# A change to a kernel

A Trainium2 kernel in raw Bass. Each change is traced through the code before it is run; then its result is given, and at the end why.

## The inputs

From the reference program:

~~~python
D_MODEL = 1024
BATCH = 1
SEQ = 256
DEPTH = 2
CHUNK = 64
Q_BLOCK = 128
N_A_LAYERS = DEPTH // 2
N_B_LAYERS = DEPTH - N_A_LAYERS
CONV_WIDTH = 31
D_FF = 4 * D_MODEL
N_HEADS = 8
QK_NOPE_DIM = 128
QK_ROPE_DIM = 64
QK_HEAD_DIM = QK_NOPE_DIM + QK_ROPE_DIM
V_HEAD_DIM = 128
Q_LORA_RANK = 384
KV_LORA_RANK = 256
ROPE_BASE = 10000.0
RMS_EPS = 1e-6
LN_EPS = 1e-5
HEAD_DIM = 64
ROPE_DIM = HEAD_DIM // 4
ROPE_THETA = 500000.0
N_FOX_HEADS = 8
N_DSA_HEADS = 8
N_MOBA_HEADS = D_MODEL // HEAD_DIM
DSA_KV_RANK = 128
DSA_NOPE_DIM = HEAD_DIM - ROPE_DIM
DSA_V_DIM = HEAD_DIM
N_IDX_HEADS = 4
IDX_DIM = 64
DSA_TOPK_MAX = 256
MOBA_BLOCK = 256
MOBA_TOPB_MAX = 3
D_FF_2 = 2816
CONV_WIDTH_2 = 3
MOBA_Q_CHUNK = 16
EPS = 1e-6
N_EVEN = (DEPTH + 1) // 2
N_ODD = DEPTH // 2
FOX_WIDTH = N_FOX_HEADS * HEAD_DIM
DSA_WIDTH = N_DSA_HEADS * HEAD_DIM
EVEN_IN_DIM = sum(EVEN_SIZES)
ODD_IN_DIM = 3 * N_MOBA_HEADS * HEAD_DIM
_drawn_inputs = setup_inputs
def setup_inputs(seed=0):
    out = dict(first_inputs(seed))
    for name, value in second_inputs(seed + 1).items():
        if name != "x":
            out[name + "_2"] = value
    return out
def setup_inputs(seed=0):
    import zlib
    import numpy as np
    out = dict(_drawn_inputs(seed))
    spreads = {}
    factors = {'conv_b_pw1': 2.865,
     'conv_ln_b': 2.749,
     'mla_q_norm_g': 3.315,
     'attn_norm_2': 8.0,
     'ffn_norm_2': 8.0,
     'final_norm_2': 2.91,
     'b_fox_f_2': 5.232,
     'g_ckv_2': 8.0,
     'w_uk_2': 2.951,
     'conv_b_2': 8.0}
    for name, (base, spread) in spreads.items():
        noise = np.random.default_rng([zlib.crc32(name.encode()), seed]).standard_normal(out[name].shape)
        drawn = base * np.exp(spread * noise) if base else spread * noise
        out[name] = __import__('jax').numpy.asarray(drawn.astype(out[name].dtype))
    for name, factor in factors.items():
        out[name] = (out[name] * factor).astype(out[name].dtype)
    return out
~~~

## The kernel

This version passes the check below. Parts that the changes do not touch are left out, as marked.

~~~python
from contextlib import ExitStack
import numpy as np
import concourse.bass as bass
from concourse import mybir
P = 128
D = 1024
T = 256
DC = D // P
TT = T // P
D_FF = 4096
FC = D_FF // P
D_FF2 = 2816
GC = D_FF2 // P
TAPS = 31
# ... lines 15 to 19 left out
U_RING = 4
# ... lines 21 to 24 left out
NOPE, ROPE = 128, 64
Q_RANK, KV_RANK = 384, 256
MOBA_HEADS = 16
HD = 64
ROPE2 = 16
IDX_HEADS = 4
TOPK = T // 4
CHUNK = 64
UNIT = 4096
HALF = UNIT // 2
SW = 256.0
SX = 4.0
SF = 1.0
INV = 1.0 / (SW * SX)
# ... lines 39 to 43 left out
RING = 4
# ... lines 45 to 79 left out
SPAN = P + T
# ... lines 81 to 85 left out
STREAM = [("pw1", 4), ("pw2", 2), ("ff1_0", 8), ("ff2_0", 8), ("kv", 1), ("dq", 1), ("ukv", 1), ("uq", 2),
# ... lines 87 to 90 left out
for _name, _n in STREAM:
# ... lines 92 to 94 left out
USED = {2 * FIRST["kv"] + 1: 3 * D - HALF, 2 * FIRST["dq"] + 1: 3 * D - HALF, 2 * FIRST["uq"]: 5 * Q_RANK,
        2 * FIRST["uq"] + 1: 5 * Q_RANK, 2 * FIRST["uq"] + 2: 2 * Q_RANK, 2 * FIRST["uq"] + 3: 1,
        2 * FIRST["even"] + 10: D, 2 * FIRST["even"] + 11: 1}
QUARTER = HALF // 4
SPREAD = {"mla": (1, 2 * FIRST["uq"] + 5, 2)}
def spread(kind, step, last):
# ... lines 101 to 108 stand in the diff
           ("b_cv_1", GC), ("b_fox", HEADS), ("w_uk2", 4 * P), ("w_uv2", HEADS * HD)]
VCOL = {}
VCOLS = 0
for _name, _n in VECTORS:
    VCOL[_name] = VCOLS
    VCOLS += _n
CONSTANTS = [("copies", CPART * PACK), ("ones", P), ("ident", P), ("rms_eps", 1), ("input_eps", 1), ("ln_eps", 1), ("mla_mask", SPAN),
             ("causal", SPAN), ("swap", P), ("swap2", P), ("cos", T), ("sin", T), ("upto", TT * T), ("pick", HEADS), ("freq2", 1), ("sign2", 1),
             ("keep", 1), ("key_rows", 2), ("query_rows", 2)]
CCOL = {}
CCOLS = 0
for _name, _n in CONSTANTS:
    CCOL[_name] = CCOLS
# ... lines 122 to 126 left out
NORM_AT = {}
NORM_CHUNKS = dict(NORMS)
for _i, (_name, _n) in enumerate(NORMS):
    NORM_AT[_name] = _i
def _starts(names):
    at, found = 0, {}
    for name in names:
# ... lines 134 to 143 stand in the diff
ADDED_AT = {_name: (DC - 1) * _i for _i, _name in enumerate(ADDED)}
BY_TOKEN = ("mix_pre_0", "layer_norm", "mix_post_0", "ffn_post_0", "mix_post_1", "ffn_post_1", "attn_0",
            "g_ckv", "attn_1", "final")
SUM_BANK = {"layer_norm": 4, "attn_0": 4}
COLUMN = {"g_ckv": 4}
SPLIT_AT = _starts(["mix_pre_0", "layer_norm", "ffn_pre_0", "mix_pre_1", "kv_norm", "q_norm", "ffn_pre_1", "attn_0",
                    "ffn2_0", "attn_1", "ffn2_1"])
def constants():
# ... lines 152 to 166 left out
    half = ROPE // 2
# ... lines 168 to 197 left out
def conformer_mla_fox_dsa_moba_kernel(nc, w_stream, vec_dram, const_dram, x_dram, pos_dram, out_dram):
    with ExitStack() as ctx:
        def sb(name, shape, dt=F32):
            return ctx.enter_context(nc.sbuf_tensor(name, shape, dt))
        def sem(name):
            return ctx.enter_context(nc.semaphore(name))
        staged = sb("staged", [P, 2, UNIT])
        w_hi = sb("w_hi", [P, 2, UNIT], F16)
        w_lo = sb("w_lo", [P, 2, UNIT], F16)
        vec = sb("vec", [P, VCOLS])
        cst = sb("cst", [P, CCOLS])
        h = sb("h", [P, DC, T])
        m = sb("m", [P, DC, T])
        sq = sb("sq", [P, DC, T])
        xn = sb("xn", [P, DC, T])
        x_hi = sb("x_hi", [P, DC, T], F16)
        x_lo = sb("x_lo", [P, DC, T], F16)
# ... lines 215 to 220 left out
        tmp = sb("tmp", [P, 4, T])
# ... lines 222 to 224 left out
        posi = sb("posi", [P, T], I32)
        scores = sb("scores", [P, 2, SPAN])
        probs = sb("probs", [P, 3, SPAN])
# ... lines 228 to 233 left out
        unused = sb("unused", [P, 1])
# ... lines 235 to 238 left out
        decay_k = sb("decay_k", [P, T])
# ... lines 240 to 243 left out
        LATE_SCALE = stat[:, 2, :]
# ... lines 245 to 249 left out
        glu_parts = probs[:].rearrange("p b n -> p (b n)").bitcast(F16).rearrange("p (b h t) -> p b h t", b=U_RING, h=2)
# ... lines 251 to 258 left out
        early = [[b.rearrange("p c t -> p (c t)") for b in parts]
                 for parts in ((x_hi[:], x_lo[:]), (f_hi[:, DC:2 * DC], f_hi[:, 2 * DC:3 * DC]))]
        EARLY = {2 * FIRST[f"up_{layer}"] + e: early[e] for layer in range(2) for e in range(2)}
        ps = ctx.enter_context(nc.psum_tensor("ps", [P, 8, 512], F32))
        STAT = ps[:, 7, 0:T]
        SPREAD_SCALE = ps[:, 6, 0:T]
        def v(name, i=0, n=1):
            return vec[:, VCOL[name] + i:VCOL[name] + i + n]
# ... lines 267 to 277 stand in the diff
        squared = sem("squared")
        m_squared = sem("m_squared")
# ... lines 280 to 286 stand in the diff
        u_lo_ready = sem("u_lo_ready")
        u_shifted = [sem(f"u_shifted_{b}") for b in range(U_RING)]
# ... lines 289 to 291 left out
        inverted = sem("inverted")
# ... lines 293 to 297 left out
        late_ready = sem("late_ready")
# ... lines 299 to 301 left out
        x_hi_ready = sem("x_hi_ready")
        x_lo_ready = sem("x_lo_ready")
        act_step = sem("act_step")
        dve_step = sem("dve_step")
        h_ready = {n: sem(f"h_ready_{n}") for n in ("mix_0", "ffn_0", "mix_1", "ffn_1", "oute", "down_0",
                                                   "outo", "down_1")}
        product = {n: sem(f"{n}_product") for n, _ in STREAM}
        drained = {n: sem(f"{n}_drained") for n, _ in STREAM if n not in h_ready}
        u_product = [sem(f"u_{i}_product") for i in range(2)]
        u_drained = [sem(f"u_{i}_drained") for i in range(2)]
        for n in ("oute", "outo", "down_0", "down_1"):
            drained[n] = h_ready[n]
# ... lines 314 to 319 stand in the diff
        ln_squared = sem("ln_squared")
        ln_rooted = sem("ln_rooted")
# ... lines 322 to 327 left out
        g_silu = [sem(f"g_silu_{i}") for i in range(2)]
        p_hi_ready = [sem(f"p_hi_ready_{i}") for i in range(2)]
# ... lines 330 to 336 stand in the diff
        m_scaled = sem("m_scaled")
        forget_sum = sem("forget_sum")
# ... lines 339 to 369 left out
        KINDS = {
            "mla": dict(heads=HEADS, latent=HEADS, terms=mla_terms, mask=lambda hd: k("mla_mask"), pair=False,
                        scale=float(NOPE + ROPE) ** -0.5, v=lambda hd, t: val[:, t, P * hd:P * hd + P]),
# ... lines 373 to 396 left out
        def even_place(n):
            return {0: (qT, 8), 1: (qT, 9), 2: (qT, 10), 3: (qT, 11), 4: (kT, 4), 5: (qT, 0), 6: (kT, 0), 7: (qT, 1),
                    8: (kT, 1), 9: (qT, 2), 12: (kT, 2), 13: (qT, 4), 14: (qT, 5), 15: (qT, 6), 18: (qT, 7), 19: (qT, 3),
# ... lines 400 to 426 stand in the diff
                    sp.dma_start(staged[:, u % 2:u % 2 + 1, 0:columns],
                                 w_stream[bass.ds(i * 2 + u, 1), :, 0:columns].rearrange("u p n -> p u n")).then_inc(
                        landed[u % 2], 16)
                with sp.Fori(0, (end - first) // 2) as i:
# ... lines 431 to 434 left out
            def write_glu(c):
                sp.wait_ge(u_lo_ready, c + 1)
                sp.dma_start(u_rows[c], glu_parts[:, c % U_RING, :, :].rearrange("p h t -> p (h t)")).then_inc(
                    u_written[c % 2], 16)
            def spread_glu(c):
                sp.wait_ge(u_written[c % 2], 16 * (c // 2 + 1))
                if c >= U_RING:
                    sp.wait_ge(conv_product, c - U_RING + 1)
                by_group = u_rows[c].rearrange("(r c) n -> c r n", r=PACK)
                for j in range(PACK):
                    sp.dma_start(shifted[c % U_RING].rearrange("p r h t -> p r (h t)")[CPART * j:CPART * j + CPART, :,
                                                                                       0:U_ROW - PACK],
                                 by_group[:, :, j:j + U_ROW - PACK]).then_inc(u_shifted[c % U_RING], 16)
            def early_unit(u):
                sp.wait_ge(lo_split, 2 * u - 2)
                sp.dma_start(staged[:, u % 2, :], w_stream[u]).then_inc(landed[u % 2], 16)
# ... lines 451 to 453 left out
            for c in range(DC):
                if c in (1, 3):
                    early_unit(4 + c // 2)
                if c + 1 < DC:
                    write_glu(c + 1)
# ... lines 459 to 464 stand in the diff
                stream(at, down, UNIT)
                at = down + dict(STREAM)[f"down_{layer}"]
                stream(down, at, D_FF2)
            for c in range(DC):
                sp.wait_ge(out_written, c + 1)
                sp.dma_start(out_dram[:, c, :], xn[:, c, :]).then_inc(stored, 16)
            sp.wait_ge(stored, 16 * DC)
        @block.tensor
        def _(pe):
            def weights(s, o, n):
                return w_hi[:, s, o:o + n], w_lo[:, s, o:o + n]
            def features(out, s, o, kc, xh, xl, fresh=None, home=None):
                for c in range(kc):
                    if fresh:
                        fresh(c)
                    at = slice(o + P * c, o + P * c + P)
                    wh, wl = (home[0][:, at], home[1][:, at]) if home else weights(s, o + P * c, P)
                    pe.matmul(out, wh, xh[:, c, :], start=(c == 0), stop=False)
                    pe.matmul(out, wh, xl[:, c, :], start=False, stop=False)
                    last = pe.matmul(out, wl, xh[:, c, :], start=False, stop=(c == kc - 1))
                return last
# ... lines 486 to 494 left out
            def together(name, n, xh, xl, fresh):
                arrived(2 * FIRST[name] + (n - 1) // 2)
                for c in range(DC):
                    fresh(c)
                    part(name, FIRST[name] % 2, 0, n, DC, xh, xl, c)
# ... lines 500 to 515 left out
            def normed(name):
                def fresh(c):
                    pe.wait_ge(x_lo_ready, SPLIT_AT[name] + c + 1)
                return fresh
# ... lines 520 to 523 left out
            def spread_scale(name, ready, value):
                pe.wait_ge(ready, value)
                o = COLUMN.get(name, 0) + TT
                for t in range(TT):
                    last = pe.matmul(ps[:, 6, P * t:P * t + P], root_col[:, o + t:o + t + 1].to_broadcast([P, P]), k("ident"),
                                     start=True, stop=True)
                last.then_inc(scale_spread, 1)
            def sums(name):
                i = NORM_AT[name]
                n = NORM_CHUNKS[name]
                if i:
                    pe.wait_ge(rooted, i)
                if name in LATE_ADDED:
                    pe.wait_ge(pool_added, (DC - 1) * (LATE_ADDED.index(name) + 1))
                    if name in BY_TOKEN:
                        by_token(6, stat[:, 4, :], True, True).then_inc(summed, 1)
                        return
                    pe.matmul(STAT, k("ones"), stat[:, 4, :], start=True, stop=True).then_inc(summed, 1)
                    return
                if name in ADDED_AT:
                    pe.wait_ge(m_added, ADDED_AT[name] + n - 1)
                    by_token(6, stat[:, 3, :], True, False)
                    if name in POSTS:
                        pe.wait_ge(last_squared, POSTS.index(name) + 1)
                    else:
                        pe.wait_ge(m_squared, ADDED_AT[name] + n)
                    by_token(6, sq[:, 1, :], False, True).then_inc(summed, 1)
                    return
                for c in range(n):
                    pe.wait_ge(squared, SQUARE_AT[name] + c + 1)
                    if name in BY_TOKEN:
                        last = by_token(6, sq[:, c, :], c == 0, c == n - 1)
                    else:
                        last = pe.matmul(STAT, k("ones"), sq[:, c, :], start=(c == 0), stop=(c == n - 1))
                last.then_inc(summed, 1)
# ... lines 559 to 579 left out
            def keep_warm(n, b=5):
                for _ in range(n):
                    pe.matmul(ps[:, b, 0:T], decay_k[:, 0:P], decay_k[:], start=True, stop=True)
# ... lines 583 to 603 left out
            def attention(kind, start=0, stop=None, behind=None):
# ... lines 605 to 608 left out
                for i in range(start, length(kind) + BEHIND_LAG[kind] if behind else stop or length(kind)):
# ... lines 610 to 632 left out
                    if 0 <= hd < H:
# ... lines 634 to 636 left out
                            pe.wait_ge(s["o_lo"], z + c - 1)
                        o = ps[:, (7, 3)[c % 2], 0:T]
# ... lines 639 to 664 stand in the diff
                for q in range(PACKS):
                    at = slice(PACK * q, PACK * q + T)
# ... lines 667 to 671 left out
            def mean(c):
                pe.wait_ge(conv_ready, c + 1)
# ... lines 674 to 680 stand in the diff
            for c in range(DC - CONV_LAG, DC):
                conv_chunk(c)
# ... lines 683 to 878 left out
            def even_slot(n):
                up_at, scores_at, turn_at, out_at, latent_at = (1, 3, 5, 3, 5) if n < EVEN_ITEMS else (2, 1, 3, 2, 1)
                def fresh(c):
# ... lines 882 to 887 left out
                    if n == 5 and c == 2:
                        pe.wait_ge(drained["even"], 4)
                        for t in range(TT):
                            last = pe.transpose(ps[:, 3, 32 * t:32 * t + 32], gate_rows[:, P * t:P * t + P],
                                                cst[32:64, CCOL["ident"] + 32:CCOL["ident"] + 64])
                        last.then_inc(gates_turned, 1)
                    if n in (5, 6) and c == 5:
                        pe.wait_ge(turned, ROPE_AT["even"] + 3)
# ... lines 896 to 902 stand in the diff
                    if n == 8 and c == 4:
                        pe.wait_ge(scaled, SCALE_AT["g_ckv"] + 1)
# ... lines 905 to 1055 left out
            for n in range(ODD_ITEMS):
                group, r, half = odd_item(n)
# ... lines 1058 to 1066 left out
                last.then_inc(product["odd"], 1)
# ... lines 1068 to 1082 left out
            sums("final")
            spread_scale("final", inverted, NORM_AT["final"] + 1)
        @block.scalar
# ... lines 1086 to 1097 stand in the diff
                    act.activation(EARLY[g][0], staged[:, g // 2 % 2, o:o + HALF], ACT.Copy, scale=SW).then_inc(hi_split, 1)
                elif g < HALVES:
                    hi(g, g // 2 % 2, 16 * (g // 4 + (g > 0)), USED.get(g, HALF))
            def quarter(g, q):
                o = HALF * (g % 2) + QUARTER * q
                act.wait_ge(landed[g // 2 % 2], 16 * (g // 4 + 1))
                ins = act.activation(w_hi[:, g // 2 % 2, o:o + QUARTER], staged[:, g // 2 % 2, o:o + QUARTER], ACT.Copy,
                                     scale=SW)
                if q == 3:
                    ins.then_inc(hi_split, 1)
            def squares(name, src, ready):
                for c in range(NORM_CHUNKS[name]):
                    ready(c)
                    act.activation(sq[:, c, :], src[:, c, :], ACT.Square).then_inc(squared, 1)
            def root(name):
                late = name in LATE
                act.wait_ge(summed, NORM_AT[name] + 1)
# ... lines 1115 to 1119 left out
                act.activation(dst, src, ACT.Sqrt, bias=k("input_eps" if late else "rms_eps"),
                               scale=(INV ** -2 if late else 1.0) / (P * NORM_CHUNKS[name])).then_inc(rooted, 1)
# ... lines 1122 to 1125 left out
            def begin(name, dst, ready, i, c, ahead=0):
                act.wait_ge(ready, i * 2 + (c + 1 + ahead))
                at = bass.ds(i * 2 + c, 1)
                act.activation(dst[:, at, :], h[:, at, :], ACT.Copy,
                               scale=vec[:, bass.ds(i * 2 + (VCOL["kv_in" if name == "mix_pre_1" else name] + c), 1)]
# ... lines 1131 to 1134 left out
            def root_next():
                act.activation(unused[:], k("rms_eps"), ACT.Sqrt)
            def his(name, dst, first=0, end=None):
                base = SCALE_AT[name]
                for c in range(first, end or NORM_CHUNKS[name]):
                    act.wait_ge(scaled, base + c + 1)
                    act.activation(dst[:, c, :], xn[:, c, :], ACT.Copy, scale=SX).then_inc(x_hi_ready, 1)
# ... lines 1142 to 1156 left out
            def attention(kind, start=0, stop=None):
                spec, s, z = KINDS[kind], A[kind], EARLIER[kind]
                H, latent = spec["heads"], spec["latent"]
                for i in range(start, stop or length(kind)):
# ... lines 1161 to 1171 left out
                    if 0 <= hd < H:
# ... lines 1173 to 1175 left out
                        act.activation(probsT[:, hd % 2, :], ps[:, (6, 2)[hd % 2], 0:SPAN], ACT.Copy).then_inc(
                            s["probsT"], 1)
                    for c, b, hd in ended(kind, i):
                        act.wait_ge(s["out"], z + hd + 1)
# ... lines 1180 to 1211 stand in the diff
                    conv_out(j - CONV_LAG - 1)
            for c in range(DC - CONV_LAG - 1, DC):
                conv_out(c)
            for c in range(DC):
                act.wait_ge(ln_centred, c + 1)
                act.activation(sq[:, c, :], conv[:, c, :], ACT.Square).then_inc(ln_squared, 1)
            act.wait_ge(ln_summed, 2)
            act.activation(root_col[:, 0:TT], ps[:, 4:4 + TT, 0], ACT.Sqrt, bias=k("ln_eps"), scale=1.0 / D).then_inc(ln_rooted, 1)
            for c in range(DC + 1):
                if c < DC:
                    act.wait_ge(ln_scaled, c + 1)
                    act.activation(xn[:, c, :], xn[:, c, :], ACT.Silu, bias=v("ln_b", c), scale=v("ln_g", c)).then_inc(
                        act_step, 1)
                if c:
                    act.wait_ge(act_step, c)
                    act.activation(x_hi[:, c - 1, :], xn[:, c - 1, :], ACT.Copy, scale=SX).then_inc(x_hi_ready, 1)
# ... lines 1228 to 1231 left out
            def mlp(layer):
# ... lines 1233 to 1237 left out
                def hidden_chunk(i, n):
                    r = tmp[:, n % 2:n % 2 + 1, :]
                    if n % 2 == 1:
                        act.wait_ge(product[one], i * 8 + (n + 1))
# ... lines 1242 to 1245 left out
                    act.activation(tmp[:, 2 + n % 2:3 + n % 2, :], r, ACT.Square)
                    act.activation(f_hi[:, bass.ds(i * 8 + n, 1), :], r, ACT.Square, scale=SF ** 0.5).then_inc(
                        f_hi_ready[layer], 1)
                for n in range(8):
                    hidden_chunk(0, n)
                with act.Fori(1, dict(STREAM)[one] // 2) as i:
# ... lines 1252 to 1258 stand in the diff
                def unit(i, s):
                    act.wait_ge(product[two], i * 2 + (s + 1))
# ... lines 1261 to 1269 left out
            def last_halves(name, e):
                u = FIRST[name] + dict(STREAM)[name] - 1
                act.wait_ge(product[name], dict(STREAM)[name])
# ... lines 1273 to 1277 left out
            for c in range(DC):
                act.activation(x_hi[:, c, :], h[:, c, :], ACT.Copy, scale=v("mix_pre_1", c)).then_inc(q_in_hi, 1)
# ... lines 1280 to 1306 left out
            for n in range(8, 12):
                half, t = (n - 8) // 2, (n - 8) % 2
# ... lines 1309 to 1346 left out
            def weighted(i):
# ... lines 1348 to 1350 left out
                act.activation(scores[:, i % 2, :], ps[:, 4 + i % 2, 0:SPAN], ACT.Relu,
                               scale=float(HD) ** -0.5 * float(IDX_HEADS) ** -0.5).then_inc(dots_relu, 1)
# ... lines 1353 to 1426 left out
            def glu_mlp(layer, last_stage):
# ... lines 1428 to 1433 left out
                def pair(i, n, parts=(True, True)):
# ... lines 1435 to 1447 left out
                    if old:
                        act.wait_ge(u_drained[layer], i * 4 + n)
                        act.activation(f_hi[:, bass.ds(i * 4 + (n - 1), 1), :], tmp[:, 3 - j:4 - j, :], ACT.Copy,
                                       scale=SF).then_inc(p_hi_ready[layer], 1)
# ... lines 1452 to 1482 left out
            def odd_evac(n):
# ... lines 1484 to 1491 left out
                act.activation(val[:, r - 4, T * group:T * group + T], ps[:, n % 2, 0:T], ACT.Copy,
                               scale=root_col[:, TT + r - 4:TT + r - 3]).then_inc(drained["odd"], 1)
# ... lines 1494 to 1536 left out
        def _(pool):
            def add_squares(name):
                base, at = (DC - 1) * LATE_ADDED.index(name), SQUARE_AT[name]
                for c in range(1, DC):
                    pool.wait_ge(squared, at + c + 1)
                    if c > 1:
                        pool.wait_ge(pool_added, base + c - 1)
                    pool.tensor_tensor(stat[:, 4, :], sq[:, 0, :] if c == 1 else stat[:, 4, :], sq[:, c, :],
                                       ALU.add).then_inc(pool_added, 1)
            def scale_gates(layer):
                pool.wait_ge(inverted, NORM_AT[f"ffn2_{layer}"] + 1)
                with pool.Fori(0, GC // 2) as i:
                    for j in range(2):
                        pool.wait_ge(g_silu[layer], i * 2 + (j + 1))
                        pool.tensor_tensor(tmp[:, j, :], tmp[:, j, :], LATE_SCALE, ALU.mult).then_inc(g_normed[layer], 1)
            def divide(kind, first, end):
                s, z = A[kind], EARLIER[kind]
                for hd in range(first, end):
                    pool.wait_ge(s["inv"], z + hd + 1)
                    for t in range(TT):
                        sl = slice(P * t, P * t + P * (t + 1))
# ... lines 1558 to 1564 stand in the diff
                pool.wait_ge(drained["even"], n + 1)
                pool.tensor_tensor(b[:, c, :], b[:, c, :], LATE_SCALE, ALU.mult).then_inc(normed_rows, 1)
            def decays(c):
                pool.wait_ge(fox_cum_ready, 2)
# ... lines 1569 to 1575 stand in the diff
            late_rows(8)
            late_rows(9)
# ... lines 1578 to 1595 left out
        def _(dve):
            steps = [0]
            def step(ins):
                steps[0] += 1
                ins.then_inc(dve_step, 1)
                return steps[0]
            def chain(ins):
                dve.wait_ge(dve_step, step(ins))
# ... lines 1604 to 1608 left out
            def split(g):
                if g in EARLY:
                    o = HALF * (g % 2)
                    dve.wait_ge(hi_split, g + 1)
                    dve.scalar_tensor_tensor(EARLY[g][1], staged[:, g // 2 % 2, o:o + HALF], SW, EARLY[g][0], ALU.mult,
                                             ALU.subtract).then_inc(lo_split, 1)
                elif g < HALVES:
                    lo(g // 2 % 2, g % 2, g + 1, USED.get(g, HALF))
# ... lines 1617 to 1623 left out
            def low(name, c, dst):
                dve.wait_ge(x_hi_ready, SPLIT_AT[name] + c + 1)
                dve.scalar_tensor_tensor(dst[1][:, c, :], h[:, c, :], v("kv_in" if name == "mix_pre_1" else name, c),
                                         dst[0][:, c, :], ALU.mult, ALU.subtract).then_inc(x_lo_ready, 1)
            def query_low(c):
                dve.wait_ge(q_in_hi, c + 1)
                dve.scalar_tensor_tensor(x_lo[:, c, :], h[:, c, :], v("mix_pre_1", c), x_hi[:, c, :], ALU.mult,
                                         ALU.subtract).then_inc(q_in_lo, 1)
# ... lines 1632 to 1635 left out
            def scale_there(name):
                if name in BY_TOKEN:
                    dve.wait_ge(scale_spread, BY_TOKEN.index(name) + 1)
                    return SPREAD_SCALE
                dve.wait_ge(inverted, NORM_AT[name] + 1)
                return stat[:, 1, :]
            def scale(name, src, gain, dst, lag=1, meanwhile=None):
                n = NORM_CHUNKS[name]
                r = scale_there(name)
                for c in range(n + lag):
                    if c == lag and meanwhile:
                        meanwhile()
                    if c < n:
                        dve.scalar_tensor_tensor(xn[:, c, :], src[:, c, :], v(gain, c), r, ALU.mult,
                                                 ALU.mult).then_inc(scaled, 1)
                    if c >= lag:
                        x_lows(name, c - lag, dst)
# ... lines 1653 to 1722 left out
            def quarter(g, q):
# ... lines 1724 to 1726 left out
                ins = dve.scalar_tensor_tensor(w_lo[at], staged[at], SW, w_hi[at], ALU.mult, ALU.subtract)
                if q == 3:
                    ins.then_inc(lo_split, 1)
            def attention(kind):
                spec, s, z = KINDS[kind], A[kind], EARLIER[kind]
                H = spec["heads"]
                for i in range(length(kind)):
# ... lines 1734 to 1752 left out
                    for c, b, hd in ended(kind, i):
                        dve.wait_ge(s["o_hi"], z + c + 1)
                        dve.scalar_tensor_tensor(x_lo[:, c, :], ps[:, b, 0:T], SX, x_hi[:, c, :], ALU.mult,
                                                 ALU.subtract).then_inc(s["o_lo"], 1)
                    for g, q in spread(kind, i - 4, i == length(kind) - 1):
                        quarter(g, q)
            def angles():
# ... lines 1760 to 1764 left out
                dve.wait_ge(late_loaded, 32)
                chain(dve.tensor_copy(sq[:, 0, :], posi[:]))
                chain(dve.tensor_scalar(sq[:, 1, :], sq[:, 0, :], k("freq2"), None, ALU.mult))
                chain(dve.tensor_scalar(sq[:, 2, :], sq[:, 1, :], float(1.0 / (2 * np.pi)), whole, ALU.mult, ALU.add))
                chain(dve.tensor_scalar(sq[:, 3, :], sq[:, 2, :], whole, None, ALU.subtract))
# ... lines 1770 to 1799 stand in the diff
                    dve.tensor_tensor(packed[:, c, :, :, :], w.unsqueeze(2).to_broadcast([P, PACKS, CPART, PACK]),
# ... lines 1801 to 1815 stand in the diff
            dve.wait_ge(ln_summed, 1)
            dve.wait_ge(conv_ready, DC)
            for c in range(DC):
                dve.scalar_tensor_tensor(conv[:, c, :], STAT, -1.0 / D, conv[:, c, :], ALU.mult, ALU.add).then_inc(
# ... lines 1820 to 1831 left out
            dve.wait_ge(tables_made, 1)
# ... lines 1833 to 2020 left out
                    dve.scalar_tensor_tensor(kT[:, 5, :], kT[:, 4, :], v("g_ckv"), r, ALU.mult, ALU.mult).then_inc(scaled, 1)
# ... lines 2022 to 2107 left out
                        dve.scalar_tensor_tensor(x_lo[:, at, :], hc, vec[:, bass.ds(i * 2 + (VCOL["attn_1"] + s), 1)],
                                                 x_hi[:, at, :], ALU.mult, ALU.subtract).then_inc(x_lo_ready, 1)
# ... lines 2110 to 2178 left out
    def fill(name, chunks, per_unit, first=0):
# ... lines 2180 to 2276 left out
~~~

## The check

Each version is built for the chip and then run in the instruction-level simulator with its race detector on. The run must end, and the outputs must be finite and agree with the reference within bounds. A version can fail by a data race, a semaphore race, a deadlock, NaN or inf, wrong values, a read of memory that it has not written, or a refusal by the build. The simulator fills memory that was never written with NaN and refuses most reads of bytes that still belong to an earlier tile. The race detector takes semaphore waits and drains, with what follows from them, as order. Queue order serves between TensorE's matmuls and transposes, except in the row-tile case below; on another engine it does not order a compute instruction's write after an earlier compute instruction's read, whatever the distance. It also counts as data races, when nothing orders them, two engines on one PSUM bank and 32-partition quadrant, reads included; two matmuls from different row tiles of one tiling mode into one bank and quadrant; and two Pool instructions in which different Q7 cores both read or both write the same 16 partitions, the cores being counted from each operand's start partition. A wait on an engine's compute instruction covers its earlier compute instructions. Most reads of SBUF or PSUM bytes last written under another tensor's name are refused, padding included.

## Change 1, to the kernel above

~~~diff
--- before.py
+++ after.py
@@ -101,8 +101,8 @@
     first, g, halves = SPREAD[kind]
     n = step - first
     return [(g + q // 4, q % 4) for q in range(max(n, 0), 4 * halves if last else min(n + 1, 4 * halves))]
-SCALED_GAINS = ("ffn_pre_0", "mix_pre_1", "kv_in", "ffn_pre_1", "attn_0", "ffn2_0", "attn_1", "ffn2_1")
-VECTORS = [*((_name, DC) for _name in SCALED_GAINS), ("mix_pre_0", DC), ("mix_post_0", DC), ("mix_post_1", DC),
+SCALED_GAINS = ("mix_pre_0", "ffn_pre_0", "mix_pre_1", "kv_in", "ffn_pre_1", "attn_0", "ffn2_0", "attn_1", "ffn2_1")
+VECTORS = [*((_name, DC) for _name in SCALED_GAINS), ("mix_post_0", DC), ("mix_post_1", DC),
            ("ffn_post_0", DC), ("ffn_post_1", DC), ("b_dw", DC), ("b_pw1", 2 * DC),
            ("ln_g", DC), ("ln_b", DC), ("b_pw2", DC), ("q_norm", Q_RANK // P), ("kv_norm", KV_RANK // P),
            ("final", DC), ("g_ckv", 1), ("taps", PACKS * PACK * DC), ("taps2_0", TAPS2 * GC), ("taps2_1", TAPS2 * GC), ("b_cv_0", GC),
@@ -134,10 +134,10 @@
         found[name] = at
         at += NORM_CHUNKS.get(name, DC)
     return found
-LATE = ("ffn_pre_0", "mix_pre_1", "ffn_pre_1", "attn_0", "ffn2_0", "attn_1", "ffn2_1")
-LATE_ADDED = ("ffn2_0", "attn_1", "ffn2_1")
+LATE = ("mix_pre_0", "ffn_pre_0", "mix_pre_1", "ffn_pre_1", "attn_0", "ffn2_0", "attn_1", "ffn2_1")
+LATE_ADDED = ("mix_pre_0", "ffn2_0", "attn_1", "ffn2_1")
 POSTS = ("mix_post_0", "ffn_post_0", "mix_post_1", "ffn_post_1")
-SCALE_AT = _starts(["mix_pre_0", "kv_norm", "q_norm", "g_ckv"])
+SCALE_AT = _starts(["kv_norm", "q_norm", "g_ckv"])
 SQUARE_AT = _starts(["mix_pre_0", "ffn_pre_0", "mix_pre_1", "kv_norm", "q_norm", "ffn_pre_1", "attn_0", "g_ckv", "ffn2_0",
                      "attn_1", "ffn2_1"])
 ADDED = (*POSTS, "final")
@@ -267,11 +267,11 @@
         def k(name, n=None):
             n = n or dict(CONSTANTS)[name]
             return cst[:, CCOL[name]:CCOL[name] + n]
-        cst_loaded = sem("cst_loaded")
-        vec_loaded = sem("vec_loaded")
-        taps_loaded = sem("taps_loaded")
+        early_loaded = sem("early_loaded")
         late_loaded = sem("late_loaded")
-        landed_early = sem("landed_early")
+        landed_early = [sem(f"landed_early_{i}") for i in range(2)]
+        early_hi = sem("early_hi")
+        early_lo = sem("early_lo")
         landed = [sem("landed_0"), sem("landed_1")]
         hi_split = sem("hi_split")
         lo_split = sem("lo_split")
@@ -280,7 +280,7 @@
         m_added = sem("m_added")
         last_squared = sem("last_squared")
         scale_spread = sem("scale_spread")
-        x_loaded = sem("x_loaded")
+        x_loaded = [sem(f"x_loaded_{i}") for i in range(2)]
         tables_made = sem("tables_made")
         pack_built = sem("pack_built")
         u_hi_ready = sem("u_hi_ready")
@@ -314,6 +314,7 @@
         out_written = sem("out_written")
         stored = sem("stored")
         glu = sem("glu")
+        gate_ready = sem("gate_ready")
         conv_ready = sem("conv_ready")
         ln_summed = sem("ln_summed")
         ln_centred = sem("ln_centred")
@@ -330,7 +331,6 @@
         p_lo_ready = [sem(f"p_lo_ready_{i}") for i in range(2)]
         swapped = sem("swapped")
         turned = sem("turned")
-        tables = sem("tables")
         sines = sem("sines")
         ckv_turned = sem("ckv_turned")
         ckv_rows = sem("ckv_rows")
@@ -400,27 +400,35 @@
                     20: (kT, 3)}.get(n)
         def even_bank(n):
             return n if n < 3 else (n - 3) % 2
+        def glu_bank(j):
+            return 2 * j if j < 3 else 2 * ((j - 3) % 2)
+        def glu_freed(j):
+            return {3: 1, 4: 2}.get(j, j - 1) if j >= 3 else 0
         def wait_from(engine, semaphore, value):
             if not isinstance(value, int) or value > 0:
                 engine.wait_ge(semaphore, value)
         block = ctx.enter_context(nc.Block())
         @block.sync
         def _(sp):
-            sp.dma_start(h[:], x_dram).then_inc(x_loaded, 16)
-            early = CCOL["mla_mask"]
-            sp.dma_start(cst[:, 0:early], const_dram[:, 0:early]).then_inc(cst_loaded, 16)
-            gains = VCOL["taps"]
-            sp.dma_start(vec[:, 0:gains], vec_dram[:, 0:gains]).then_inc(vec_loaded, 16)
-            def load(u, s):
-                sp.dma_start(staged[:, s:s + 1, :], w_stream[bass.ds(u, 1)].rearrange("u p n -> p u n")).then_inc(
-                    landed[s], 16)
-            for e in range(2):
-                half = slice(HALF * e, HALF * e + HALF)
-                sp.dma_start(staged[:, 0, half], w_stream[0, :, half]).then_inc((landed_early, landed[0])[e], 16)
-            load(1, 1)
-            sp.dma_start(vec[:, gains:], vec_dram[:, gains:]).then_inc(taps_loaded, 16)
-            sp.dma_start(cst[:, early:], const_dram[:, early:]).then_inc(late_loaded, 16)
-            sp.dma_start(posi[:], pos_dram).then_inc(late_loaded, 16)
+            gains, early = VCOL["taps"], CCOL["mla_mask"]
+            def first_output(q):
+                at = slice(D * q, D * q + D)
+                sp.dma_start(staged[:, 0, at], w_stream[0, :, at]).then_inc(landed_early[q % 2] if q < 3 else landed[0], 16)
+            sp.dma_start(vec[:, 0:gains], vec_dram[:, 0:gains]).then_inc(early_loaded, 16)
+            first_output(0)
+            for q in range(2):
+                sp.dma_start(h[:, 4 * q:4 * q + 4, :], x_dram[:, 4 * q:4 * q + 4, :]).then_inc(x_loaded[q], 16)
+            first_output(1)
+            sp.wait_ge(early_loaded, 16)
+            sp.dma_start(cst[:, 0:early], const_dram[:, 0:early]).then_inc(early_loaded, 16)
+            sp.wait_ge(landed_early[0], 16)
+            first_output(2)
+            first_output(3)
+            sp.wait_ge(landed_early[1], 16)
+            sp.dma_start(staged[:, 1, 0:HALF], w_stream[1, :, 0:HALF]).then_inc(landed_early[1], 16)
+            sp.dma_start(staged[:, 1, HALF:], w_stream[1, :, HALF:]).then_inc(landed[1], 16)
+            sp.wait_ge(early_loaded, 32)
+            sp.dma_start(vec[:, gains:], vec_dram[:, gains:]).then_inc(early_loaded, 16)
             def stream(first, end, columns):
                 def unit(i, u):
                     sp.wait_ge(lo_split, i * 4 + (2 * u - 2))
@@ -459,6 +467,8 @@
                 spread_glu(c)
             early_unit(6)
             early_unit(7)
+            sp.dma_start(cst[:, early:], const_dram[:, early:]).then_inc(late_loaded, 16)
+            sp.dma_start(posi[:], pos_dram).then_inc(late_loaded, 16)
             at = 8
             for layer in range(2):
                 down = FIRST[f"down_{layer}"]
@@ -639,26 +649,32 @@
                         pT = probsT[:, hd % 2, :]
                         pe.matmul(o, spec["v"](hd, 0), pT[:, 0:T], start=True, stop=False)
                         pe.matmul(o[:, P:T], spec["v"](hd, 1), pT[:, T:SPAN], start=False, stop=True).then_inc(s["out"], 1)
-            pe.wait_ge(dve_step, 2)
-            keep_warm(7)
-            pe.wait_ge(cst_loaded, 16)
-            sums("mix_pre_0")
-            spread_scale("mix_pre_0", inverted, NORM_AT["mix_pre_0"] + 1)
-            keep_warm(4)
-            together("pw1", 2, x_hi, x_lo, normed("mix_pre_0"))
+            pe.wait_ge(dve_step, 1)
+            keep_warm(9, 7)
             def glu_chunk(j):
                 u, s = FIRST["pw1"] + j // 2, (FIRST["pw1"] + j // 2) % 2
+                def norm_sums(c):
+                    if c == 1:
+                        pe.wait_ge(early_loaded, 32)
+                        sums("mix_pre_0")
+                    if c == 6:
+                        spread_scale("mix_pre_0", inverted, NORM_AT["mix_pre_0"] + 1)
                 for e in range(2):
                     n = 2 * j + e
-                    if e == 0:
+                    if j < 2 and e == 0:
+                        pe.wait_ge(early_lo, j + 1)
+                    elif e == 0 or j < 2:
                         arrived(2 * u + j % 2)
-                    if j >= 2:
-                        pe.wait_ge((drained["pw1"], glu)[e], j - 1)
-                    features(ps[:, n % RING, 0:T], s, n % 4 * DC * P, DC, x_hi, x_lo).then_inc(product["pw1"], 1)
+                    if j >= 3:
+                        pe.wait_ge(drained["pw1"], 2 * glu_freed(j) - 1 + e)
+                    features(ps[:, glu_bank(j) + e, 0:T], s, n % 4 * DC * P, DC, x_hi, x_lo,
+                             normed("mix_pre_0") if n == 0 else norm_sums if n == 3 else None).then_inc(product["pw1"], 1)
             def conv_chunk(c):
                 b = 4 + c % 3
                 pe.wait_ge(u_shifted[c % U_RING], SHIFTED * (c // U_RING + 1))
                 pe.wait_ge(pack_built, 2 * c + 2)
+                if c == 0:
+                    pe.wait_ge(drained["pw1"], 6)
                 if c >= 3:
                     pe.wait_ge(conv_ready, c - 2)
                 u = shifted[c % U_RING]
@@ -674,7 +690,7 @@
                 last = pe.matmul(STAT, k("ones"), conv[:, c, :], start=(c == 0), stop=(c == DC - 1))
                 if c == DC - 1:
                     last.then_inc(ln_summed, 1)
-            for j in range(1, DC):
+            for j in range(DC):
                 glu_chunk(j)
                 if j >= CONV_LAG:
                     conv_chunk(j - CONV_LAG)
@@ -896,7 +912,7 @@
                         dot(2 * n - 10)
                         dot(2 * n - 9)
                     if n == 6 and c == 1:
-                        pe.wait_ge(late_ready, 1)
+                        pe.wait_ge(late_ready, 2)
                         sums("g_ckv")
                     if n == 7 and c == 1:
                         spread_scale("g_ckv", inverted, NORM_AT["g_ckv"] + 1)
@@ -1086,12 +1102,12 @@
         def _(act):
             def hi(g, s, at, n=HALF):
                 o = HALF * (g % 2)
-                if g:
+                if g != 2:
                     act.wait_ge(landed[s], at)
                 act.activation(w_hi[:, s, o:o + n], staged[:, s, o:o + n], ACT.Copy, scale=SW).then_inc(hi_split, 1)
             def split(g):
-                if g == 0:
-                    act.wait_ge(landed_early, 16)
+                if g == 2:
+                    act.wait_ge(landed_early[1], 32)
                 if g in EARLY:
                     o = HALF * (g % 2)
                     act.wait_ge(landed[g // 2 % 2], 16 * (g // 4 + 1))
@@ -1180,32 +1196,45 @@
                         act.activation(x_hi[:, c, :], ps[:, b, 0:T], ACT.Copy, scale=SX).then_inc(s["o_hi"], 1)
                     for g, q in spread(kind, i, False):
                         quarter(g, q)
-            act.wait_ge(x_loaded, 16)
-            squares("mix_pre_0", h, lambda c: None)
+            def first_output(q):
+                act.wait_ge(landed_early[q % 2] if q < 3 else landed[0], 32 if q == 2 else 16)
+                at = slice(D * q, D * q + D)
+                act.activation(w_hi[:, 0, at], staged[:, 0, at], ACT.Copy, scale=SW).then_inc((early_hi, hi_split)[q % 2], 1)
+            def first_squares(chunks):
+                for c in chunks:
+                    act.activation(sq[:, c, :], h[:, c, :], ACT.Square).then_inc(squared, 1)
+            root_next()
+            first_output(0)
+            act.wait_ge(tables_made, 1)
+            for c in range(DC):
+                act.wait_ge(x_loaded[c // 4], 16)
+                act.activation(x_hi[:, c, :], h[:, c, :], ACT.Copy, scale=v("mix_pre_0", c)).then_inc(x_hi_ready, 1)
+            first_output(1)
+            first_squares(range(4))
+            first_output(2)
+            first_output(3)
+            first_squares(range(4, DC))
+            split(2)
             root("mix_pre_0")
-            split(0)
-            his("mix_pre_0", x_hi, 0, 3)
-            split(1)
-            his("mix_pre_0", x_hi, 3, DC)
-            for g in range(2, 4):
-                split(g)
+            act.activation(unused[:], k("rms_eps"), ACT.Sigmoid)
+            split(3)
             def conv_out(c):
                 act.wait_ge(conv_product, c + 1)
                 act.activation(conv[:, c, :], ps[:, 4 + c % 3, 0:T], ACT.Identity, bias=v("b_dw", c)).then_inc(
                     conv_ready, 1)
             u0 = FIRST["pw1"]
-            act.wait_ge(tables_made, 1)
+            act.wait_ge(tables_made, 2)
             for j in range(DC):
-                act.wait_ge(product["pw1"], 2 * j + 1)
+                act.wait_ge(drained["pw1"], 2 * j + 1)
                 if j >= 2:
                     act.wait_ge(glu, j - 1)
-                act.activation(m[:, 2 * (j % 2), :], ps[:, 2 * j % RING, 0:T], ACT.Sigmoid, bias=v("b_pw1", DC + j),
-                               scale=INV).then_inc(drained["pw1"], 1)
+                act.activation(m[:, 2 * (j % 2), :], tmp[:, j % 2, :], ACT.Sigmoid, bias=v("b_pw1", DC + j)).then_inc(
+                    gate_ready, 1)
                 act.wait_ge(glu, j + 1)
                 if j >= U_RING:
                     act.wait_ge(u_shifted[j - U_RING], SHIFTED)
                 act.activation(glu_parts[:, j % U_RING, 0, TAPS - 1:TAPS - 1 + T], m[:, 2 * (j % 2) + 1, :], ACT.Copy,
-                               scale=INV * SX).then_inc(u_hi_ready, 1)
+                               scale=SX).then_inc(u_hi_ready, 1)
                 act.wait_ge(product["pw1"], 2 * j + 2)
                 split(2 * u0 + j + 4)
                 if j >= CONV_LAG + 1:
@@ -1252,7 +1281,7 @@
                     for n in range(8):
                         hidden_chunk(i, n)
                 if layer == 0:
-                    act.wait_ge(tables, 1)
+                    act.wait_ge(tables_made, 6)
                     act.activation(tmp[:, 2, :], tmp[:, 0, :], ACT.Sin).then_inc(sines, 1)
                     act.activation(tmp[:, 3, :], tmp[:, 0, :], ACT.Sin, scale=0.5).then_inc(sines, 1)
                 u0, units = FIRST[two], dict(STREAM)[two]
@@ -1558,7 +1587,7 @@
                         last = pool.tensor_tensor(probs[:, hd % 3, sl], probs[:, hd % 3, sl],
                                                   peak[:, hd % 2, 6 + t:7 + t].to_broadcast([P, P * (t + 1)]), ALU.mult)
                     last.then_inc(s["norm"], 1)
-            pool.wait_ge(late_loaded, 32)
+            add_squares("mix_pre_0")
             divide("mla", 0, HEADS)
             def late_rows(n):
                 b, c = even_place(n)
@@ -1569,7 +1598,7 @@
                 for hd in (2 * c, 2 * c + 1):
                     pool.tensor_tensor(decay_q[:, hd, :], decay_base, cst[:, CCOL["pick"] + hd:CCOL["pick"] + hd + 1].to_broadcast(
                         [P, T]), ALU.mult).then_inc(decay_rows, 1)
-            pool.wait_ge(late_ready, 1)
+            pool.wait_ge(late_ready, 2)
             for n in (4, 5, 6, 7):
                 late_rows(n)
             decays(0)
@@ -1770,30 +1799,49 @@
                 chain(dve.scalar_tensor_tensor(sq[:, 1, :], sq[:, 3, :], -turn1, sq[:, 1, :], ALU.mult, ALU.add))
                 chain(dve.scalar_tensor_tensor(sq[:, 1, :], sq[:, 3, :], -turn2, sq[:, 1, :], ALU.mult, ALU.add))
                 chain(dve.scalar_tensor_tensor(sq[:, 1, :], sq[:, 3, :], -turn3, sq[:, 1, :], ALU.mult, ALU.add))
-                dve.tensor_scalar(tmp[:, 0, :], sq[:, 1, :], 3.1415925, -3.1415925, ALU.min, ALU.max).then_inc(tables, 1)
+                dve.tensor_scalar(tmp[:, 0, :], sq[:, 1, :], 3.1415925, -3.1415925, ALU.min, ALU.max).then_inc(tables_made, 1)
                 dve.wait_ge(sines, 2)
                 step(dve.tensor_scalar(sin2[:], tmp[:, 2, :], k("sign2"), None, ALU.mult))
                 chain(dve.tensor_tensor(cos2[:], tmp[:, 3, :], tmp[:, 3, :], ALU.mult))
                 chain(dve.tensor_scalar(cos2[:], cos2[:], -2.0, 1.0, ALU.mult, ALU.add))
+            step(dve.memset(decay_k[:], 0.0))
             dve.memset(pad[:], 0.0)
             dve.memset(logf_rows[:], 0.0)
-            chain(dve.memset(decay_k[:], 0.0))
-            step(dve.memset(probs[:], 0.0))
+            dve.wait_ge(early_loaded, 16)
+            at = slice(VCOL[SCALED_GAINS[0]], VCOL[SCALED_GAINS[-1]] + DC)
+            dve.tensor_scalar(vec[:, at], vec[:, at], SX, None, ALU.mult).then_inc(tables_made, 1)
+            dve.memset(probs[:], 0.0)
+            def first_output(q):
+                dve.wait_ge((early_hi, hi_split)[q % 2], q // 2 + 1)
+                at = slice(D * q, D * q + D)
+                dve.scalar_tensor_tensor(w_lo[:, 0, at], staged[:, 0, at], SW, w_hi[:, 0, at], ALU.mult,
+                                         ALU.subtract).then_inc((early_lo, lo_split)[q % 2], 1)
+            first_output(0)
+            dve.wait_ge(tables_made, 1)
+            for c in range(DC):
+                low("mix_pre_0", c, (x_hi, x_lo))
+            first_output(1)
+            first_output(2)
+            first_output(3)
+            at = slice(VCOL["b_dw"], VCOL["b_dw"] + DC)
+            dve.tensor_scalar(vec[:, at], vec[:, at], 1.0 / INV, None, ALU.mult).then_inc(tables_made, 1)
+            split(2)
+            split(3)
             invert("mix_pre_0")
-            dve.wait_ge(vec_loaded, 16)
-            scale("mix_pre_0", h, "mix_pre_0", (x_hi, x_lo), 3, lambda: split(0))
-            split(1)
-            at = slice(VCOL[SCALED_GAINS[0]], VCOL[SCALED_GAINS[-1]] + DC)
-            dve.tensor_scalar(vec[:, at], vec[:, at], SX, None, ALU.mult)
-            at = slice(VCOL["b_dw"], VCOL["b_pw1"] + DC)
-            dve.tensor_scalar(vec[:, at], vec[:, at], 1.0 / INV, None, ALU.mult).then_inc(tables_made, 1)
-            dve.wait_ge(taps_loaded, 16)
+            dve.tensor_copy(LATE_SCALE, scale_there("mix_pre_0")).then_inc(late_ready, 1)
+            def late_pair(j):
+                dve.wait_ge(product["pw1"], 2 * j + 1)
+                dve.tensor_tensor(tmp[:, j % 2, :], ps[:, glu_bank(j), 0:T], LATE_SCALE, ALU.mult).then_inc(drained["pw1"], 1)
+                dve.wait_ge(product["pw1"], 2 * j + 2)
+                dve.tensor_tensor(tmp[:, 2 + j % 2, :], ps[:, glu_bank(j) + 1, 0:T], LATE_SCALE, ALU.mult).then_inc(
+                    drained["pw1"], 1)
+            dve.wait_ge(late_ready, 1)
+            late_pair(0)
+            dve.wait_ge(early_loaded, 48)
             dve.tensor_copy(copies16, k("copies")).then_inc(tables_made, 1)
             dve.tensor_scalar(taps_hi, v("taps", 0, TAP_COLS), SW, None, ALU.mult).then_inc(tables_made, 1)
-            dve.wait_ge(tables_made, 3)
+            dve.wait_ge(tables_made, 4)
             dve.scalar_tensor_tensor(taps_lo, v("taps", 0, TAP_COLS), SW, taps_hi, ALU.mult, ALU.subtract).then_inc(tables_made, 1)
-            split(2)
-            split(3)
             def pack(c):
                 for taps, packed in ((taps_hi, pack_hi), (taps_lo, pack_lo)):
                     w = taps[:, PACKS * PACK * c:PACKS * PACK * (c + 1)].rearrange("p (q r) -> p q r", q=PACKS)
@@ -1801,15 +1849,17 @@
                                       copies16.rearrange("p (m r) -> p m r", r=PACK).unsqueeze(1).to_broadcast(
                                           [P, PACKS, CPART, PACK]), ALU.mult).then_inc(pack_built, 1)
             u0 = FIRST["pw1"]
-            dve.wait_ge(tables_made, 4)
+            dve.wait_ge(tables_made, 5)
             for j in range(DC):
-                dve.wait_ge(drained["pw1"], j + 1)
-                dve.wait_ge(product["pw1"], 2 * j + 2)
-                dve.scalar_tensor_tensor(m[:, 2 * (j % 2) + 1, :], ps[:, (2 * j + 1) % RING, 0:T], v("b_pw1", j),
+                if j:
+                    late_pair(j)
+                dve.wait_ge(drained["pw1"], 2 * j + 2)
+                dve.wait_ge(gate_ready, j + 1)
+                dve.scalar_tensor_tensor(m[:, 2 * (j % 2) + 1, :], tmp[:, 2 + j % 2, :], v("b_pw1", j),
                                          m[:, 2 * (j % 2), :], ALU.add, ALU.mult).then_inc(glu, 1)
                 dve.wait_ge(u_hi_ready, j + 1)
                 dve.scalar_tensor_tensor(glu_parts[:, j % U_RING, 1, TAPS - 1:TAPS - 1 + T], m[:, 2 * (j % 2) + 1, :],
-                                         INV * SX, glu_parts[:, j % U_RING, 0, TAPS - 1:TAPS - 1 + T], ALU.mult,
+                                         SX, glu_parts[:, j % U_RING, 0, TAPS - 1:TAPS - 1 + T], ALU.mult,
                                          ALU.subtract).then_inc(u_lo_ready, 1)
                 split(2 * u0 + j + 4)
                 pack(j)
~~~

### Trace

1. Hunks in order.
 - `SCALED_GAINS`, `VECTORS`: `mix_pre_0` joins the gains that are scaled by SX.
 - `LATE`, `LATE_ADDED`, `SCALE_AT`: the first norm becomes late; the index bases shift.
 - Semaphores: `early_loaded` replaces three, `landed_early` and `x_loaded` become pairs, `early_hi`, `early_lo` and `gate_ready` are new, `tables` is folded into `tables_made`.
 - `glu_bank`, `glu_freed`: PSUM banks 0 to 5 for the pw1 pairs.
 - SP: new load order for `vec`, `h`, `cst` and `staged`; late constants move behind `early_unit(7)`.
 - PE: `together` goes, `glu_chunk` covers j=0 to 7, the sums sit inside n=3.
 - ACT: `root_next()`, four quarter splits, raw `x_hi`, squares, sigmoid from `tmp`.
 - Pool: `add_squares("mix_pre_0")` replaces the wait on `late_loaded`; `late_ready` becomes 2.
 - DVE: quarter splits, `low`, `LATE_SCALE`, `late_pair`, renumbered `tables_made`.

2. Do the DMA counts mix? On `early_loaded`, SP waits for 16 before `cst[:, 0:early]` and for 32 before the taps, so 16, 32 and 48 each name one finished set. On `landed_early[0]`, q=0 gives 16 and SP waits for it before q=2 gives 32. `landed_early[1]` does the same with q=1 and the first half of unit 1. `landed[0]` gets 16 from q=3, and `landed[1]` gets 16 from the second half of unit 1. The later value for g=4, `16 * (g // 4 + (g > 0))` = 32, still fits. Nothing is ambiguous.

3. Split counts: ACT raises `early_hi` for q=0,2 and `hi_split` for q=1,3, so `hi_split` is 2 before `split(2)`. DVE waits for `q // 2 + 1`, giving 1,1,2,2. `lo_split` reaches 2 after q=3, and g=2,3 make 4, as before. On PE, n=0 waits for `early_lo` 1 and n=2 for 2; n=1 and n=3 call `arrived(0)` and `arrived(1)`. Its body is left out, but its uses match half counts. The counts agree with the old numbering.

4. PSUM: j=0..7 start at banks 0,2,4,0,2,0,2,0. The wait is `2 * glu_freed(j) - 1 + e`: j=3 waits for 1,2 (pair 0); j=4 for 3,4 (pair 1); j=5 for 7,8 (pair 3); j=6 for 9,10 (pair 4); j=7 for 11,12 (pair 5). Each names the pair last held there. Conv chunk 0 takes bank 4 after `drained["pw1"]` 6, which is pair 2. Bank 6 is read by the `LATE_SCALE` copy before any drain, so conv chunk 2 follows it. The value of `CONV_LAG` is left out; with a lag of at least 2 the wait for 6 has its product already issued.

5. Does the late scale deadlock? PE at n=3, c=1 waits for `pool_added` 7, inside `sums`. Pool needs `squared` up to 8, which ACT gives after quarters 0 to 3, with no PE product needed. `root` then needs `summed`, and DVE's `invert` needs `rooted`. `spread_scale` at c=6 needs `inverted`. DVE's `split(2)` and `split(3)` need `hi_split` 3 and 4. ACT runs `split(2)`, `root`, then `split(3)`, while DVE runs both splits before `invert`. ACT's `root` waits for PE and Pool, and through them for no DVE work from `split(2)` on, so DVE gets its 4. PE reaches n=3 without pair drains. No cycle.

6. Arithmetic: products carry SW*SX. The late root scales by INV^-2, so `LATE_SCALE` holds INV/rms and `tmp` holds the true normalised product. `b_pw1` is now unscaled in its first half too, fitting DVE's add to `tmp`; its second half, the bias of `ACT.Sigmoid`, was never scaled, and the `Sigmoid` on `tmp` needs no scale. The value path writes with SX instead of INV*SX. `b_dw` alone is still multiplied by 1/INV. The value of `input_eps` is left out; the other late norms use it. The values agree.

7. `tmp` reuse: `late_pair(j)` rewrites row j%2, which ACT read at j-2; DVE passed `gate_ready` for that earlier pair. Row 2+j%2 was read by DVE at j-2, and the wait on `u_hi_ready` covers ACT's wait for that `glu`. These close. `tables_made` counts 1 gains, 2 b_dw, 3 copies, 4 taps_hi, 5 taps_lo, 6 angles, all from DVE; the waits match. `late_ready` 2 follows the new first increment.

8. Start of each engine's program. PE: `pe.wait_ge(dve_step, 1)` is met by the first step, the memset of `decay_k`, which is what `keep_warm(9, 7)` reads. DVE: `early_loaded` 16 guards the gains. ACT: the first added line is `root_next()`, whose body is `act.activation(unused[:], k("rms_eps"), ACT.Sqrt)`. That reads one column of `cst`. Who writes it before the read?

9. `rms_eps` stands in `CONSTANTS` before `mla_mask`, so it lies in `cst[:, 0:early]`. Its only visible writer is `sp.dma_start(cst[:, 0:early], const_dram[:, 0:early]).then_inc(early_loaded, 16)`. That DMA is issued after `sp.wait_ge(early_loaded, 16)`, met by the `vec` load. ACT has no wait before `root_next()`: the lines above it are function definitions, and the old opening wait `act.wait_ge(x_loaded, 16)` is gone. The first wait comes afterwards, in `first_output(0)`, on `landed_early[0]`, which does not cover `cst` either.

10. Is the order supplied from the other side, by SP waiting for ACT before the DMA? SP waits only for `early_loaded` 16, raised by its own DMA. The Trainium skill's architecture page says engines run in parallel and synchronise only through semaphores. So ACT's read and the DMA's write of the same bytes are unordered. Earlier versions read `cst` on ACT only in `root`, after `summed`, which PE raised behind `cst_loaded`.

11. What is read? In time the ACT read almost surely precedes the DMA, so it also meets unwritten bytes, filled with NaN. The result goes to `unused`, a throwaway. The later `act.activation(unused[:], k("rms_eps"), ACT.Sigmoid)` follows `root`, whose `summed` wait inherits PE's `early_loaded` 32, so that one is ordered.

12. Remaining place: Pool loses `late_loaded`. Its late constant, `pick`, is read in `decays` behind `fox_cum_ready`, long after DVE waited for `late_loaded` 32 in `angles`. This closes as far as the lines show.

13. Weighing: banks, counts and scaling hold. The one certain fault is `root_next()` at ACT's head, reading `cst` with nothing ordering it against the DMA that fills it. It holds on every schedule. It may surface instead as an unwritten or NaN read; the unordered pair makes a data race the forecast.

Verdict before the run: it fails with a data race (chance of passing: 8 in 100).

### Result

The version read memory that it had not written, or went out of bounds.

~~~text
RuntimeError: Attempt to read data for sbuf tensor cst (id: 10) accessed memory that's uninitialized
~~~

## Trying a fix

Steps 8 to 11 found this fault: the message's `cst` is the tensor of `k("rms_eps")`, which `root_next()` reads at ACT's head before the load raising `early_loaded` to 32. ACT has to wait for 32 first; doing so after `first_output(1)` leaves the first weight and `x_hi` work unblocked.

~~~diff
--- before.py
+++ after.py
@@ -1204,5 +1204,4 @@
                 for c in chunks:
                     act.activation(sq[:, c, :], h[:, c, :], ACT.Square).then_inc(squared, 1)
-            root_next()
             first_output(0)
             act.wait_ge(tables_made, 1)
@@ -1211,4 +1210,6 @@
                 act.activation(x_hi[:, c, :], h[:, c, :], ACT.Copy, scale=v("mix_pre_0", c)).then_inc(x_hi_ready, 1)
             first_output(1)
+            act.wait_ge(early_loaded, 32)
+            root_next()
             first_squares(range(4))
             first_output(2)
~~~

The wait at 32 names the finished `vec` and `cst` loads, so the read finds `rms_eps` written and ordered. SP reaches both loads without waiting for ACT, so no cycle forms, and the later increment to 48 is issued after SP itself waits for 32. The squares still precede `root`. The remaining risk is a second fault hidden by the early stop: a late constant, the shifted norm indices or a `tmp` row. The printed counts agree, which favours a pass. Chance of passing: 77 in 100.

The patched version passed the check.

The run confirms that the wait for 32 and the later `root_next()` close the fault, and that no further fault was hidden on the simulated run; the patched version was not run on a chip. The patch cures the fault. It gives up the dummy `Sqrt` at ACT's head, before the first weight quarter; where the build then places the table load is not printed. The later `Sigmoid` read of `rms_eps` needs no mending, since it follows `root`.

## Why change 1 failed

The deciding rule is that most reads of memory never written are refused, even when the result is thrown away. It comes from the check. Before the change `root`, which waits for `summed`, was ACT's first printed reader of `cst`, and PE raised `summed` only behind `pe.wait_ge(cst_loaded, 16)`.

On a chip the early read would take whatever bytes SBUF held, and its result goes to the throwaway `unused`. No printed line reads `unused`, so the outputs would likely be unharmed (not run). Only the checker objects.

The trace in hindsight. Steps 8 to 11 found the right instruction, operand and missing wait, and step 11 even stated that the read "almost surely precedes the DMA" and meets unwritten bytes. Step 13 then chose the data race over it, on the ground that the missing order holds on every schedule, which says nothing about which fault is met first. ACT's read has no wait in front of it, while the DMA on `cst` sits behind another DMA's completion, and the Trainium skill puts the fixed cost of a DMA at about 2 µs. The unwritten read fails at that access, whereas a race needs the DMA's write as its second party, and that comes later.

Step 10 is right that nothing orders the pair. Its last sentence is too wide: the printed layer norm activation on ACT also reads `cst`, through `bias=k("ln_eps")`, so `root` was not the only reader, though that read comes later and does not touch the verdict. Step 13's "It holds on every schedule" is true of the missing order, whereas the unwritten read depends on timing, which here is heavily one-sided. The trace named no second fault, and the patched version showed none.

To carry over. When a change moves any read towards the head of an engine's program, a dummy activation whose result is thrown away included, check that its operand is already written and waited for. If the only writer is a DMA held behind another DMA, forecast the unwritten read ahead of the race.
